# A change to a kernel

A Trainium2 kernel in Tile for eight cores. Each change is traced through the code before it is run; then its result is given, and at the end why.

## The inputs

From the reference program:

~~~python
D_MODEL = 1024
BATCH = 1
SEQ = 512
DEPTH = 1
N_HEADS = 8
HEAD_DIM = 64
V_DIM = 2 * HEAD_DIM
QK_WIDTH = N_HEADS * 2 * HEAD_DIM
ATTN_WIDTH = N_HEADS * V_DIM
Q_BLOCK = 128
SSM_WIDTH = D_MODEL // 2
SSM_GROUP = 16
SSM_GROUPS = SSM_WIDTH // SSM_GROUP
SSM_STATE = 64
DT_MIN = 1e-3
DT_MAX = 1e-1
D_FF = 4 * D_MODEL
N_BUCKETS = 32
MAX_DISTANCE = 128
EPS = 1e-6
IN_WIDTH = 2 * QK_WIDTH + ATTN_WIDTH + SSM_WIDTH + 2 * D_MODEL
SPLITS = [QK_WIDTH, 2 * QK_WIDTH, 2 * QK_WIDTH + ATTN_WIDTH,
          2 * QK_WIDTH + ATTN_WIDTH + SSM_WIDTH,
          2 * QK_WIDTH + ATTN_WIDTH + SSM_WIDTH + D_MODEL]
kernel_name = 'hybrid_diffattn_s5_gated_block'
~~~

The reference program's inputs, by name, type and shape, before any split over the cores:

~~~text
x: bfloat16 [1, 512, 1024]
g_mix: bfloat16 [1, 1024]
w_in: bfloat16 [1, 1024, 5632]
lambda_q1: bfloat16 [1, 64]
lambda_k1: bfloat16 [1, 64]
lambda_q2: bfloat16 [1, 64]
lambda_k2: bfloat16 [1, 64]
subln_g: bfloat16 [1, 128]
rel_bias: bfloat16 [32, 8]
ssm_a_re: bfloat16 [1, 32, 64]
ssm_a_im: bfloat16 [1, 32, 64]
ssm_log_dt: bfloat16 [1, 32]
ssm_b_re: bfloat16 [1, 32, 64, 16]
ssm_b_im: bfloat16 [1, 32, 64, 16]
ssm_c_re: bfloat16 [1, 32, 16, 64]
ssm_c_im: bfloat16 [1, 32, 16, 64]
ssm_d: bfloat16 [1, 512]
w_glu: bfloat16 [1, 512, 2048]
w_out: bfloat16 [1, 1024, 1024]
g_mlp: bfloat16 [1, 1024]
w1: bfloat16 [1, 1024, 4096]
w2: bfloat16 [1, 4096, 1024]
g_final: bfloat16 [1024]
~~~

## The kernel

This version passes the check below.

~~~python
import math
import ml_dtypes
import numpy as np
import concourse.bass as bass
from concourse import mybir
from concourse.masks import make_identity
AX = ("core_a", "core_b", "hbm")
BF = mybir.dt.bfloat16
F32 = mybir.dt.float32
FP16 = mybir.dt.float16
ACT = mybir.ActivationFunctionType
ALU = mybir.AluOpType
XAX = mybir.AxisListType.X
GROUPS = [list(range(8))]
EPS = 1e-6
NEG = -1e30
TWO_PI = 2.0 * math.pi
C1 = 6.28125
C2 = TWO_PI - C1
MAGIC = 12582912.0
def input_shard_spec():
    return {
        "rel_bias": (None, AX),
        "ssm_a_re": (None, AX, None),
        "ssm_a_im": (None, AX, None),
        "ssm_log_dt": (None, AX),
        "ssm_b_re": (None, AX, None, None),
        "ssm_b_im": (None, AX, None, None),
        "ssm_c_re": (None, AX, None, None),
        "ssm_c_im": (None, AX, None, None),
        "ssm_d": (None, AX),
        "w1": (None, None, AX),
        "w2": (None, AX, None),
    }
def _bucket_onehot():
    n = np.arange(384)
    rel = 255 - n
    r = np.maximum(rel, 0)
    large = 16 + (
        np.log(np.maximum(r, 1).astype(np.float32) / np.float32(16))
        / np.float32(math.log(128 / 16))
        * np.float32(16)
    ).astype(np.int32)
    large = np.minimum(large, 31)
    b = np.where(r < 16, r, large)
    oh = np.zeros((33, 384), np.float32)
    for i in range(384):
        if rel[i] >= 0:
            oh[b[i], i] = 1.0
        else:
            oh[32, i] = 1.0
    return oh.astype(ml_dtypes.bfloat16)
def _f32_consts():
    p = np.arange(128)
    c = np.zeros((128, 264), np.float32)
    c[:, 0:4] = [1, 2, 3, 4]
    c[:, 4:132] = 4 * np.arange(128)[None, :]
    c[:, 132:260] = ((p[:, None] // 8) == (p[None, :] // 8)) / 1024.0
    c[:, 260] = p // 64 == 0
    c[:, 261] = p // 64 == 1
    c[:, 262] = (p // 16) % 2 == 0
    c[:, 263] = (p // 16) % 2 == 1
    return c
def _sel_consts():
    p = np.arange(128)
    s = np.zeros((128, 8, 128), np.float32)
    for m in range(8):
        s[p, m, (p % 16) * 8 + m] = 1.0
    return s.reshape(128, 1024).astype(ml_dtypes.bfloat16)
def kernel(tc, ins, outs):
    nc = tc.nc
    out = outs[0]
    V, S, P, T, SP = nc.vector, nc.scalar, nc.gpsimd, nc.tensor, nc.sync
    oh_d = nc.inline_tensor(_bucket_onehot(), name="bucket_onehot")
    cf_d = nc.inline_tensor(_f32_consts(), name="f32_consts")
    sel_d = nc.inline_tensor(_sel_consts(), name="sel_consts")
    scr = nc.dram_tensor("toeplitz_scratch", [128, 384], BF)
    with (
        tc.sbuf_pool(name="sb", bufs=1) as sb,
        tc.sbuf_pool(name="wk", bufs=4) as wk,
        tc.psum_pool(name="ps", bufs=4) as ps,
        tc.psum_pool(name="ps2", bufs=2) as ps2,
    ):
        def bank(name, dtype=F32):
            return ps.tile([128, 512 if dtype == F32 else 1024], dtype, name=name, tag="bank")
        def pair(name):
            return ps2.tile([128, 2, 512], F32, name=name, tag="sps")
        def tile(shape, dtype, name):
            return sb.tile(shape, dtype, name=name)
        zero = tile([128, 512], BF, "zero")
        V.memset(zero[:], 0.0)
        ident = tile([128, 128], BF, "ident")
        make_identity(nc, ident[:])
        x_sb = tile([128, 4, 1024], BF, "x_sb")
        xv = ins["x"][0].rearrange("(n p) d -> p n d", p=128)
        prow = tile([1, 768], BF, "prow")
        ldt4 = tile([1, 4], BF, "ldt4")
        gm8 = tile([8, 128], BF, "gm8")
        SP.dma_start(out=x_sb[:, 0, :], in_=xv[:, 0, :])
        SP.dma_start(out=ldt4[:], in_=ins["ssm_log_dt"][:, :])
        SP.dma_start(out=prow[:, 256:512], in_=ins["ssm_a_im"][0].rearrange("g p -> (g p)").unsqueeze(0))
        SP.dma_start(out=x_sb[:, 1, :], in_=xv[:, 1, :])
        SP.dma_start(out=prow[:, 0:256], in_=ins["ssm_a_re"][0].rearrange("g p -> (g p)").unsqueeze(0))
        SP.dma_start(out=gm8[:], in_=ins["g_mix"][0].rearrange("(k p) -> k p", p=128))
        SP.dma_start(out=x_sb[:, 2, :], in_=xv[:, 2, :])
        SP.dma_start(out=x_sb[:, 3, :], in_=xv[:, 3, :])
        pid = SP.partition_id()
        w_in = ins["w_in"][0].rearrange("(k p) c -> p k c", p=128)
        def load_cols(name, base, width):
            t = tile([128, 8, width], BF, name)
            SP.dma_start(out=t[:], in_=w_in[:, :, bass.ds(pid * width + base, width)])
            return t
        wu = load_cols("wu", 3072, 64)
        wq = load_cols("wq", 0, 128)
        wkk = load_cols("wkk", 1024, 128)
        rb = tile([33, 1], BF, "rb")
        V.memset(rb[32:33, :], NEG)
        SP.dma_start(out=rb[0:32, :], in_=ins["rel_bias"][:, :])
        oh = tile([33, 384], BF, "oh")
        SP.dma_start(out=oh[:], in_=oh_d[:, :])
        wvg = tile([128, 8, 3, 128], BF, "wvg")
        for j, base in enumerate((2048, 3584, 4608)):
            SP.dma_start(out=wvg[:, :, j, :], in_=w_in[:, :, bass.ds(pid * 128 + base, 128)])
        lamr = tile([1, 4, 64], BF, "lamr")
        for j, nm_ in enumerate(["lambda_q1", "lambda_k1", "lambda_q2", "lambda_k2"]):
            SP.dma_start(out=lamr[:, j, :], in_=ins[nm_][:, :])
        dcol = tile([64, 1], BF, "dcol")
        SP.dma_start(out=dcol[:], in_=ins["ssm_d"][0].unsqueeze(1))
        sublg = tile([128, 128], BF, "sublg")
        SP.dma_start(out=sublg[:], in_=ins["subln_g"][0].partition_broadcast(128))
        gl8 = tile([16, 128], BF, "gl8")
        SP.dma_start(out=gl8[0:8, :], in_=ins["g_mlp"][0].rearrange("(k p) -> k p", p=128))
        gf8 = tile([8, 128], BF, "gf8")
        SP.dma_start(out=gf8[:], in_=ins["g_final"].rearrange("(k p) -> k p", p=128))
        cf = tile([128, 264], F32, "cf")
        P.dma_start(out=cf[:], in_=cf_d[:, :])
        b_sb = tile([128, 2, 2, 16], BF, "b_sb")
        c_sb = tile([64, 2, 64], BF, "c_sb")
        for j, bn in enumerate(["ssm_b_re", "ssm_b_im"]):
            P.dma_start(out=b_sb[:, j, :, :], in_=ins[bn][0].rearrange("(t g) p h -> (g p) t h", t=2))
        identf = tile([128, 128], F32, "identf")
        make_identity(nc, identf[:])
        for j, cn in enumerate(["ssm_c_re", "ssm_c_im"]):
            P.dma_start(out=c_sb[:, j, :], in_=ins[cn][0].rearrange("g h p -> (g h) p"))
        wglu = tile([128, 4, 2, 128], BF, "wglu")
        wglu_v = ins["w_glu"][0].rearrange("(r g h) c -> r h g c", r=8, g=4)
        for hf in range(2):
            for r in range(8):
                SP.dma_start(
                    out=wglu[r * 16:(r + 1) * 16, :, hf, :],
                    in_=wglu_v[r, :, :, bass.ds(pid * 128 + hf * 1024, 128)],
                )
        wout = tile([128, 8, 1024], BF, "wout")
        SP.dma_start(out=wout[:], in_=ins["w_out"][0].rearrange("(r c) d -> c r d", c=128))
        xo64 = tile([128, 1024], BF, "xo64")
        SP.dma_start(out=xo64[0:64, :], in_=ins["x"][0][bass.ds(pid * 64, 64), :])
        w1 = tile([128, 8, 512], BF, "w1")
        SP.dma_start(out=w1[:], in_=ins["w1"][0].rearrange("(k p) c -> p k c", p=128))
        w2 = tile([128, 4, 1024], BF, "w2")
        SP.dma_start(out=w2[:], in_=ins["w2"][0].rearrange("(k p) c -> p k c", p=128))
        sel = tile([128, 8, 128], BF, "sel")
        SP.dma_start(out=sel[:], in_=sel_d[:, :].rearrange("p (i t) -> p i t", i=8))
        one_f = tile([1, 128], F32, "one_f")
        V.memset(one_f[:], 1.0)
        one_b = tile([1, 1], BF, "one_b")
        V.memset(one_b[:], 1.0)
        epsc = tile([128, 1], F32, "epsc")
        V.memset(epsc[:], EPS)
        mhalf = tile([128, 4], F32, "mhalf")
        V.memset(mhalf[:], -0.5)
        dummy = tile([128, 1], F32, "dummy")
        lr = tile([128, 2, 5], F32, "lr")
        li = tile([128, 2, 5], F32, "li")
        V.memset(lr[:], 1.0)
        V.memset(li[:], 0.0)
        bs = tile([128, 2, 8, 64], BF, "bs")
        V.memset(bs[:], 0.0)
        cl = tile([128, 2, 2, 4, 64], BF, "cl")
        dmask = tile([128, 2, 128], F32, "dmask")
        xs = tile([128, 2, 2, 129], BF, "xs")
        P.memset(xs[:, :, :, 0:1], 0.0)
        P.memset(dmask[:], 1.0)
        P.memset(dmask[:, :, 0:1], 0.0)
        P.memset(cl[:], 0.0)
        P.memset(xo64[64:128, :], 0.0)
        def rsqrt(dst, src, n):
            V.tensor_scalar(dst, src, EPS, None, op0=ALU.add)
            P.tensor_tensor(dst, dst, mhalf[:, 0:n], op=ALU.pow)
        pre = pair("pre")
        for i in range(4):
            T.matmul(pre[:, 0, :], zero[:, 0:128], zero[:], start=True, stop=True)
        V.tensor_copy(
            prow[:, 512:768].rearrange("o (g p) -> o g p", g=4),
            ldt4[:].unsqueeze(2).broadcast_to([1, 4, 64]),
        )
        ssq = tile([128, 4], F32, "ssq")
        x2b = tile([128, 4, 1032], BF, "x2b")
        parts = [x_sb[:, i, :] for i in range(4)]
        for n in range(3):
            S.activation(x2b[:, n, 0:1024], x_sb[:, n, :], ACT.Square, scale=1.0 / 32.0, accum_out=ssq[:, n:n + 1])
        pts = [bank(f"pt{kk}", BF) for kk in range(4)]
        def xpose(n):
            for k in range(8):
                T.transpose(
                    pts[k // 2][:, (k % 2) * 512 + n * 128:(k % 2) * 512 + (n + 1) * 128],
                    x_sb[:, n, k * 128:(k + 1) * 128], ident[:],
                )
        xpose(0)
        xpose(1)
        xpose(2)
        prm = pre[:, 1, :]
        for j in range(6):
            T.matmul(prm[:, 16 + j:17 + j], prow[:, j * 128:(j + 1) * 128], one_b[:], start=True, stop=True)
        T.matmul(prm[:, 0:8], gm8[:], ident[0:8, 0:8], start=True, stop=True)
        xpose(3)
        pcol = tile([128, 3, 2], F32, "pcol")
        V.tensor_copy(pcol[:], prm[:, 16:22].rearrange("p (a t) -> p a t", a=3))
        gcol = tile([128, 8], F32, "gcol")
        V.tensor_copy(gcol[:], prm[:, 0:8])
        dt = tile([128, 2], F32, "dt")
        S.activation(dt[:], pcol[:, 2, :], ACT.Exp)
        V.scalar_tensor_tensor(
            x2b[:, 3, 0:1024], x_sb[:, 3, :], 1.0 / 1024.0, x_sb[:, 3, :], op0=ALU.mult, op1=ALU.mult,
            accum_out=ssq[:, 3:4],
        )
        rstd = tile([128, 4], F32, "rstd")
        rsqrt(rstd[:], ssq[:], 4)
        ar, ai = pcol[:, 0, :], pcol[:, 1, :]
        ard = tile([128, 2], F32, "ard")
        V.tensor_tensor(ard[:], ar, dt[:], op=ALU.mult)
        earg = tile([128, 2, 4], F32, "earg")
        V.tensor_tensor(
            earg[:], cf[:, 0:4].unsqueeze(1).broadcast_to([128, 2, 4]),
            ard[:].unsqueeze(2).broadcast_to([128, 2, 4]), op=ALU.mult,
        )
        mag = tile([128, 2, 4], F32, "mag")
        S.activation(mag[:], earg[:], ACT.Exp)
        S.activation(dummy[:], epsc[:], ACT.Sin)
        xgT = tile([128, 8, 512], BF, "xgT")
        def xg_v(k):
            V.tensor_scalar(
                xgT[:, k, :], pts[k // 2][:, (k % 2) * 512:(k % 2 + 1) * 512], gcol[:, k:k + 1], None, op0=ALU.mult
            )
        def xg_s(k):
            S.activation(
                xgT[:, k, :], pts[k // 2][:, (k % 2) * 512:(k % 2 + 1) * 512], ACT.Copy, scale=gcol[:, k:k + 1]
            )
        th = tile([128, 2], F32, "th")
        V.tensor_tensor(th[:], ai, dt[:], op=ALU.mult)
        kr = tile([128, 2], F32, "kr")
        V.tensor_scalar(kr[:], th[:], 1.0 / TWO_PI, MAGIC, op0=ALU.mult, op1=ALU.add)
        V.tensor_scalar(kr[:], kr[:], MAGIC, None, op0=ALU.subtract)
        V.scalar_tensor_tensor(th[:], kr[:], -C1, th[:], op0=ALU.mult, op1=ALU.add)
        V.scalar_tensor_tensor(th[:], kr[:], -C2, th[:], op0=ALU.mult, op1=ALU.add)
        V.tensor_scalar(th[:], th[:], 1.0 / TWO_PI, None, op0=ALU.mult)
        xg_v(0)
        xg_s(1)
        thb = th[:].unsqueeze(2)
        ans = tile([128, 2, 2, 4], F32, "ans")
        V.tensor_tensor(
            ans[:, :, 0, :], cf[:, 0:4].unsqueeze(1).broadcast_to([128, 2, 4]), thb.broadcast_to([128, 2, 4]),
            op=ALU.mult,
        )
        V.tensor_scalar(ans[:, :, 1, :], ans[:, :, 0, :], 0.25, None, op0=ALU.add)
        ansk = tile([128, 2, 2, 4], F32, "ansk")
        V.tensor_scalar(ansk[:], ans[:], MAGIC, MAGIC, op0=ALU.add, op1=ALU.subtract)
        V.tensor_tensor(ans[:], ans[:], ansk[:], op=ALU.subtract)
        scs = tile([128, 2, 2, 4], F32, "scs")
        S.activation(scs[:], ans[:], ACT.Sin, scale=TWO_PI)
        ang = tile([128, 2, 2, 128], F32, "ang")
        P.tensor_tensor(
            ang[:, :, 0, :], cf[:, 4:132].unsqueeze(1).broadcast_to([128, 2, 128]),
            thb.broadcast_to([128, 2, 128]), op=ALU.mult,
        )
        xg_v(2)
        xg_s(3)
        xg_v(4)
        rrep = tile([128, 4, 128], F32, "rrep")
        V.tensor_copy(rrep[:], rstd[:].unsqueeze(2).broadcast_to([128, 4, 128]))
        xg_v(5)
        xg_s(6)
        xg_v(7)
        pu = bank("pu")
        pq = bank("pq")
        rps = pair("rps")
        for k in range(8):
            T.matmul(pu[0:64, :], wu[:, k, :], xgT[:, k, :], start=(k == 0), stop=(k == 7))
            T.matmul(pq[:], wq[:, k, :], xgT[:, k, :], start=(k == 0), stop=(k == 7))
            if k == 4:
                for n in range(4):
                    T.transpose(rps[:, 0, n * 128:(n + 1) * 128], rrep[:, n, :], identf[:])
        rbc = tile([128, 512], F32, "rbc")
        S.copy(rbc[:], rps[:, 0, :])
        V.tensor_tensor(lr[:, :, 1:5], mag[:], scs[:, :, 1, :], op=ALU.mult)
        V.tensor_tensor(li[:, :, 1:5], mag[:], scs[:, :, 0, :], op=ALU.mult)
        den = tile([128, 2], F32, "den")
        tmp2 = tile([128, 2], F32, "tmp2")
        V.tensor_tensor(den[:], ar, ar, op=ALU.mult)
        V.tensor_tensor(tmp2[:], ai, ai, op=ALU.mult)
        V.tensor_tensor(den[:], den[:], tmp2[:], op=ALU.add)
        V.reciprocal(den[:], den[:])
        nr = tile([128, 2], F32, "nr")
        V.tensor_scalar(nr[:], lr[:, :, 1], -1.0, None, op0=ALU.add)
        ni = li[:, :, 1]
        cr = tile([128, 2], F32, "cr")
        ci = tile([128, 2], F32, "ci")
        tmp3 = tile([128, 2], F32, "tmp3")
        tmp4 = tile([128, 2], F32, "tmp4")
        V.tensor_tensor(cr[:], nr[:], ar, op=ALU.mult)
        V.tensor_tensor(tmp4[:], ni, ai, op=ALU.mult)
        V.tensor_tensor(ci[:], ni, ar, op=ALU.mult)
        V.tensor_tensor(tmp3[:], nr[:], ai, op=ALU.mult)
        V.tensor_tensor(cr[:], cr[:], tmp4[:], op=ALU.add)
        V.tensor_tensor(ci[:], ci[:], tmp3[:], op=ALU.subtract)
        V.tensor_tensor(cr[:], cr[:], den[:], op=ALU.mult)
        V.tensor_tensor(ci[:], ci[:], den[:], op=ALU.mult)
        cer = tile([128, 2, 4], F32, "cer")
        cei = tile([128, 2, 4], F32, "cei")
        tm4 = tile([128, 2, 4], F32, "tm4")
        tm5 = tile([128, 2, 4], F32, "tm5")
        crb = cr[:].unsqueeze(2).broadcast_to([128, 2, 4])
        cib = ci[:].unsqueeze(2).broadcast_to([128, 2, 4])
        V.tensor_tensor(cer[:], lr[:, :, 0:4], crb, op=ALU.mult)
        V.tensor_tensor(tm4[:], li[:, :, 0:4], cib, op=ALU.mult)
        V.tensor_tensor(cei[:], lr[:, :, 0:4], cib, op=ALU.mult)
        V.tensor_tensor(tm5[:], li[:, :, 0:4], crb, op=ALU.mult)
        V.tensor_tensor(cer[:], cer[:], tm4[:], op=ALU.subtract)
        V.tensor_tensor(cei[:], cei[:], tm5[:], op=ALU.add)
        bl = tile([128, 2, 2, 4, 16], F32, "bl")
        bt0 = tile([128, 2, 4, 16], F32, "bt0")
        bt1 = tile([128, 2, 4, 16], F32, "bt1")
        bt2 = tile([128, 2, 4, 16], F32, "bt2")
        bt3 = tile([128, 2, 4, 16], F32, "bt3")
        def bcB(j):
            return b_sb[:, j, :, :].unsqueeze(2).broadcast_to([128, 2, 4, 16])
        def bcE(t_):
            return t_[:].unsqueeze(3).broadcast_to([128, 2, 4, 16])
        P.tensor_tensor(bt1[:], bcE(cei), bcB(1), op=ALU.mult)
        V.tensor_tensor(bt0[:], bcE(cer), bcB(0), op=ALU.mult)
        V.tensor_tensor(bt2[:], bcE(cer), bcB(1), op=ALU.mult)
        V.tensor_tensor(bt3[:], bcE(cei), bcB(0), op=ALU.mult)
        V.tensor_tensor(bl[:, :, 1, :, :], bt2[:], bt3[:], op=ALU.add)
        V.tensor_tensor(bl[:, :, 0, :, :], bt0[:], bt1[:], op=ALU.subtract)
        msk = cf[:, 260:262].unsqueeze(1).unsqueeze(3).broadcast_to([128, 8, 2, 16])
        for t in range(2):
            V.tensor_tensor(
                bs[:, t, :, t * 32:(t + 1) * 32].rearrange("p a (g h) -> p a g h", g=2),
                bl[:, t, :, :, :].rearrange("p r e h -> p (r e) h").unsqueeze(2).broadcast_to([128, 8, 2, 16]),
                msk, op=ALU.mult,
            )
        uT = tile([64, 512], BF, "uT")
        V.tensor_tensor(uT[:], pu[0:64, :], rbc[0:64, :], op=ALU.mult)
        u4 = uT[:].rearrange("p (c j) -> p j c", j=4)
        P.tensor_scalar(ang[:, :, 1, :], ang[:, :, 0, :], 0.25, None, op0=ALU.add)
        dec = tile([128, 2, 2, 128], F32, "dec")
        for t in range(2):
            S.activation(dec[:, t, :, :], dmask[:], ACT.Copy, scale=mag[:, t, 3:4])
        cz = tile([64, 2, 128], BF, "cz")
        for g in range(2):
            S.activation(cz[:, :, g * 64:(g + 1) * 64], c_sb[:], ACT.Copy, scale=cf[0:64, 262 + g:263 + g])
        pkk = bank("pkk")
        for k in range(8):
            T.matmul(pkk[:], wkk[:, k, :], xgT[:, k, :], start=(k == 0), stop=(k == 7))
        pcz = bank("pcz", BF)
        for ri in range(2):
            T.transpose(pcz[:, ri * 64:(ri + 1) * 64], cz[:, ri, :], ident[0:64, 0:64])
        ct = tile([128, 2, 64], F32, "ct")
        S.copy(ct[:], pcz[:, 0:128].rearrange("p (r c) -> p r c", r=2))
        angk = tile([128, 2, 2, 128], F32, "angk")
        V.tensor_scalar(angk[:], ang[:], MAGIC, MAGIC, op0=ALU.add, op1=ALU.subtract)
        V.tensor_tensor(ang[:], ang[:], angk[:], op=ALU.subtract)
        sc = tile([128, 2, 2, 128], F32, "sc")
        S.activation(sc[:], ang[:], ACT.Sin, scale=TWO_PI)
        blT = tile([64, 2, 8, 128], BF, "blT")
        for t in range(2):
            pb = bank("pb", BF)
            for q in range(8):
                T.transpose(pb[0:64, q * 128:(q + 1) * 128], bs[:, t, q, :], ident[:])
            if t == 0:
                V.tensor_copy(blT[:, t, :, :], pb[0:64, :].rearrange("p (q s) -> p q s", q=8))
            else:
                S.copy(blT[:, t, :, :], pb[0:64, :].rearrange("p (q s) -> p q s", q=8))
        ct0 = tile([128, 2, 64], BF, "ct0")
        S.copy(ct0[:, 0, :], pcz[:, 0:64])
        S.mul(ct0[:, 1, :], pcz[:, 64:128], -1.0)
        qT = tile([128, 512], FP16, "qT")
        V.scalar_tensor_tensor(qT[:], pq[:], 0.125, rbc[:], op0=ALU.mult, op1=ALU.mult)
        rbb = tile([33, 128], BF, "rbb")
        P.tensor_copy(rbb[:], rb[:].broadcast_to([33, 128]))
        pv = pair("pv")
        T.matmul(pv[:, 0, 0:384], rbb[:], oh[:], start=True, stop=True)
        vrow = tile([128, 384], BF, "vrow")
        S.copy(vrow[:], pv[:, 0, 0:384])
        bt = tile([128, 512], BF, "bt")
        SP.dma_start(out=scr[:, :], in_=vrow[:])
        skew = bass.AP(tensor=scr, offset=127, ap=[[383, 128], [1, 256]])
        SP.dma_start(out=bt[:, 256:512], in_=skew)
        P.tensor_copy(bt[:, 0:256], vrow[:, 0:1].broadcast_to([128, 256]))
        psS = bank("psS")
        for t in range(2):
            for ri in range(2):
                o = (t * 2 + ri) * 128
                for j in range(4):
                    T.matmul(psS[:, o:o + 128], blT[:, t, ri * 4 + 3 - j, :], u4[:, j, :], start=(j == 0), stop=(j == 3))
        c1 = tile([128, 2, 4, 32], F32, "c1")
        c2 = tile([128, 2, 4, 32], F32, "c2")
        c3 = tile([128, 2, 4, 32], F32, "c3")
        c4 = tile([128, 2, 4, 32], F32, "c4")
        def bcC(ri):
            return ct[:, ri, :].rearrange("p (t c) -> p t c", t=2).unsqueeze(2).broadcast_to([128, 2, 4, 32])
        def bcL(t_):
            return t_[:, :, 1:5].unsqueeze(3).broadcast_to([128, 2, 4, 32])
        P.tensor_tensor(c1[:], bcC(0), bcL(lr), op=ALU.mult)
        P.tensor_tensor(c2[:], bcC(1), bcL(li), op=ALU.mult)
        scb = tile([128, 2, 2, 128], BF, "scb")
        S.copy(scb[:], sc[:])
        kT = tile([128, 512], FP16, "kT")
        V.tensor_tensor(kT[:], pkk[:], rbc[:], op=ALU.mult)
        sview = psS[:].rearrange("p (t r c) -> p t r c", t=2, r=2)
        cosb = sc[:, :, 1, :].unsqueeze(2).broadcast_to([128, 2, 2, 128])
        sinb = sc[:, :, 0, :].unsqueeze(2).broadcast_to([128, 2, 2, 128])
        p1 = tile([128, 2, 2, 128], F32, "p1")
        p2 = tile([128, 2, 2, 128], F32, "p2")
        V.tensor_tensor(p1[:], sview, cosb, op=ALU.mult)
        V.tensor_tensor(p2[:], sview, sinb, op=ALU.mult)
        rr = tile([128, 2, 2, 128], F32, "rr")
        P.tensor_tensor(rr[:, :, 1, :], p1[:, :, 1, :], p2[:, :, 0, :], op=ALU.subtract)
        V.tensor_tensor(rr[:, :, 0, :], p1[:, :, 0, :], p2[:, :, 1, :], op=ALU.add)
        P.tensor_tensor(c3[:], bcC(0), bcL(li), op=ALU.mult)
        P.tensor_tensor(c4[:], bcC(1), bcL(lr), op=ALU.mult)
        for t in range(2):
            P.tensor_tensor(cl[:, t, 0, :, t * 32:(t + 1) * 32], c1[:, t, :, :], c2[:, t, :, :], op=ALU.subtract)
        pk = bank("pk")
        for m in range(4):
            for t in range(2):
                for ri in range(2):
                    T.matmul(
                        pk[0:64, m * 64 + t * 32:m * 64 + (t + 1) * 32],
                        bs[:, t, ri * 4 + m, :], ct0[:, ri, t * 32:(t + 1) * 32],
                        start=(ri == 0), stop=(ri == 1),
                    )
        km = tile([64, 4, 64], BF, "km")
        dcf = tile([64, 1], F32, "dcf")
        P.tensor_copy(dcf[:], dcol[:])
        S.copy(km[:, 1:4, :], pk[0:64, 64:256].rearrange("p (m c) -> p m c", m=3))
        V.scalar_tensor_tensor(
            km[:, 0, :], identf[0:64, 0:64], dcf[:], pk[0:64, 0:64], op0=ALU.mult, op1=ALU.add
        )
        v_sb = tile([128, 4, 128], BF, "v_sb")
        tg = tile([128, 4, 2, 128], BF, "tg")
        rhalf = tile([128, 4], F32, "rhalf")
        V.tensor_scalar(rhalf[:], rstd[:], 0.5, None, op0=ALU.mult)
        def vgates(n):
            pvg = bank("pvg")
            for k in range(8):
                T.matmul(
                    pvg[:, 0:384], xgT[:, k, n * 128:(n + 1) * 128],
                    wvg[:, k, :, :].rearrange("p a c -> p (a c)"), start=(k == 0), stop=(k == 7),
                )
            S.activation(v_sb[:, n, :], pvg[:, 0:128], ACT.Copy, scale=rstd[:, n:n + 1])
            S.activation(
                tg[:, n, :, :], pvg[:, 128:384].rearrange("p (a c) -> p a c", a=2), ACT.Tanh, scale=rhalf[:, n:n + 1]
            )
        mixT = tile([128, 512], BF, "mixT")
        gyA = tile([128, 8, 256], BF, "gyA")
        ga2 = tile([128, 4, 128], BF, "ga2")
        gs8 = tile([128, 4, 128], BF, "gs8")
        def glu(i):
            pz = bank("pz")
            for g in range(4):
                a = (i // 2) * 4 + g
                T.matmul(
                    pz[:, 0:256], gyA[:, a, (i % 2) * 128:(i % 2 + 1) * 128],
                    wglu[:, g, :, :].rearrange("p a c -> p (a c)"), start=(g == 0), stop=(g == 3),
                )
            tz = wk.tile([128, 128], BF, name="tz")
            S.activation(tz[:], pz[:, 128:256], ACT.Tanh, scale=0.25)
            gz = wk.tile([128, 128], BF, name="gz")
            V.scalar_tensor_tensor(gz[:], tz[:], 1.0, pz[:, 0:128], op0=ALU.add, op1=ALU.mult)
            gz2 = tile([128, 128], BF, f"gz2_{i}")
            P.tensor_tensor(gz2[:], gz[:], gs8[:, i, :], op=ALU.mult)
            return gz2
        def scores(i):
            W = (i + 1) * 128
            sps = pair("sps")
            for m in range(2):
                T.matmul(sps[:, m, 0:W], ident[:], bt[:, 512 - W:512], start=True, stop=False)
            for m in range(2):
                T.matmul(
                    sps[:, m, 0:W], qT[m * 64:(m + 1) * 64, i * 128:(i + 1) * 128], kT[m * 64:(m + 1) * 64, 0:W],
                    start=False, stop=True,
                )
            nm = wk.tile([128, 2], F32, name="nm")
            V.tensor_reduce(nm[:], sps[:, :, 0:W], axis=XAX, op=ALU.max, negate=True)
            e_sb = wk.tile([128, 2, 512], BF, name="e_sb")
            l_sb = wk.tile([128, 2], F32, name="l_sb")
            for m in range(2):
                S.activation(
                    e_sb[:, m, 0:W], sps[:, m, 0:W], ACT.Exp, bias=nm[:, m:m + 1], accum_out=l_sb[:, m:m + 1]
                )
            return e_sb, l_sb
        def weights(i, e_sb, l_sb):
            W = (i + 1) * 128
            rl = wk.tile([128, 1], F32, name="rl")
            V.reciprocal(rl[:], l_sb[:, 1:2])
            cfac = wk.tile([128, 1], F32, name="cfac")
            V.scalar_tensor_tensor(cfac[:], l_sb[:, 0:1], rl[:], nlam[:], op0=ALU.mult, op1=ALU.mult)
            w_sb = wk.tile([128, 512], BF, name="w_sb", tag="w_sb")
            V.scalar_tensor_tensor(
                w_sb[:, 0:W], e_sb[:, 1, 0:W], cfac[:], e_sb[:, 0, 0:W], op0=ALU.mult, op1=ALU.add
            )
            epsl = wk.tile([128, 1], F32, name="epsl")
            V.scalar_tensor_tensor(epsl[:], l_sb[:, 0:1], EPS, l_sb[:, 0:1], op0=ALU.mult, op1=ALU.mult)
            pw = bank("pw", BF)
            for b in range(i + 1):
                T.transpose(pw[:, b * 128:(b + 1) * 128], w_sb[:, b * 128:(b + 1) * 128], ident[:])
            wT = wk.tile([128, 512], BF, name="wT")
            S.copy(wT[:, 0:W], pw[:, 0:W])
            po = bank("po")
            for b in range(i + 1):
                T.matmul(po[:, 0:128], wT[:, b * 128:(b + 1) * 128], v_sb[:, b, :], start=(b == 0), stop=(b == i))
            osq = wk.tile([128, 128], BF, name="osq")
            oss = wk.tile([128, 1], F32, name="oss")
            S.activation(osq[:], po[:, 0:128], ACT.Square, scale=128.0 ** -0.5, accum_out=oss[:])
            V.tensor_tensor(oss[:], oss[:], epsl[:], op=ALU.add)
            ors = wk.tile([128, 1], F32, name="ors")
            P.tensor_tensor(ors[:], oss[:], mhalf[:, 0:1], op=ALU.pow)
            return po, ors
        def mix(i, po, ors, gz2):
            ma = wk.tile([128, 128], BF, name="ma")
            V.scalar_tensor_tensor(ma[:], po[:, 0:128], ors[:], ga2[:, i, :], op0=ALU.mult, op1=ALU.mult)
            mx = wk.tile([128, 128], BF, name="mx")
            P.tensor_tensor(mx[:], ma[:], gz2[:], op=ALU.add)
            pm = bank("pm", BF)
            T.transpose(pm[:, 0:128], mx[:], ident[:])
            S.copy(mixT[:, i * 128:(i + 1) * 128], pm[:, 0:128])
        def lambda_col():
            lp = tile([1, 2, 64], F32, "lp")
            lr4 = lamr[:].rearrange("o (a b) d -> o a b d", a=2)
            V.tensor_tensor(lp[:], lr4[:, :, 0, :], lr4[:, :, 1, :], op=ALU.mult)
            ls = tile([1, 2], F32, "ls")
            V.tensor_reduce(ls[:], lp[:], axis=XAX, op=ALU.add)
            S.activation(ls[:], ls[:], ACT.Exp)
            lam = tile([1, 1], F32, "lam")
            V.tensor_tensor(lam[:], ls[:, 1:2], ls[:, 0:1], op=ALU.subtract)
            V.tensor_scalar(lam[:], lam[:], -0.2, None, op0=ALU.add)
            plam = bank("plam")
            T.matmul(plam[:, 0:1], one_f[:], lam[:], start=True, stop=True)
            T.matmul(plam[:, 8:16], gl8[0:8, :], ident[0:8, 0:8], start=True, stop=True)
            V.tensor_copy(nlam[:], plam[:, 0:1])
            V.tensor_copy(glcol[:], plam[:, 8:16])
        nlam = tile([128, 1], F32, "nlam")
        glcol = tile([128, 8], F32, "glcol")
        sg4 = tile([128, 128], BF, "sg4")
        P.tensor_scalar(sg4[:], sublg[:], 0.4, None, op0=ALU.mult)
        es, os_, gz2s = {}, {}, {}
        vgates(0)
        es[3] = scores(3)
        rs = tile([128, 2, 2, 128], BF, "rs")
        V.tensor_tensor_scan(
            rs[:].rearrange("p t r c -> p (t r c)"), dec[:].rearrange("p t r c -> p (t r c)"),
            rr[:].rearrange("p t r c -> p (t r c)"), 0.0, op0=ALU.mult, op1=ALU.add,
        )
        for t in range(2):
            V.scalar_tensor_tensor(
                cl[:, t, 1, :, t * 32:(t + 1) * 32], c3[:, t, :, :], -1.0, c4[:, t, :, :],
                op0=ALU.mult, op1=ALU.subtract,
            )
        t1 = tile([128, 2, 2, 128], BF, "t1")
        t2 = tile([128, 2, 2, 128], BF, "t2")
        V.tensor_tensor(t1[:], rs[:], scb[:, :, 1, :].unsqueeze(2).broadcast_to([128, 2, 2, 128]), op=ALU.mult)
        V.tensor_tensor(t2[:], rs[:], scb[:, :, 0, :].unsqueeze(2).broadcast_to([128, 2, 2, 128]), op=ALU.mult)
        V.tensor_tensor(xs[:, :, 0, 1:129], t1[:, :, 0, :], t2[:, :, 1, :], op=ALU.subtract)
        V.tensor_tensor(xs[:, :, 1, 1:129], t1[:, :, 1, :], t2[:, :, 0, :], op=ALU.add)
        es[2] = scores(2)
        py = bank("py")
        yv = py[:, 0:256].rearrange("p (c j) -> p j c", j=4)
        for hf in range(2):
            o = hf * 64
            first = True
            for j in range(4):
                for i in range(j + 1):
                    T.matmul(
                        yv[o:o + 64, j, :], km[:, j - i, :], u4[:, i, o:o + 64],
                        start=first, stop=False, skip_group_check=True,
                    )
                    first = False
        for hf in range(2):
            o = hf * 64
            for j in range(4):
                for t in range(2):
                    for ri in range(2):
                        T.matmul(
                            yv[o:o + 64, j, :], cl[:, t, ri, j, :], xs[:, t, ri, o:o + 64],
                            start=False, stop=(t == 1 and ri == 1), skip_group_check=True,
                        )
        ysb = tile([128, 256], F32, "ysb")
        y2 = tile([128, 256], F32, "y2")
        S.activation(y2[:], py[:, 0:256], ACT.Square, scale=math.sqrt(0.044715))
        S.copy(ysb[:], py[:, 0:256])
        V.scalar_tensor_tensor(y2[:], y2[:], 1.0, ysb[:], op0=ALU.add, op1=ALU.mult)
        yth = tile([128, 256], F32, "yth")
        S.activation(yth[:], y2[:], ACT.Tanh, scale=math.sqrt(2.0 / math.pi))
        lambda_col()
        gy = tile([128, 256], BF, "gy")
        V.scalar_tensor_tensor(gy[:], yth[:], 1.0, ysb[:], op0=ALU.add, op1=ALU.mult)
        mixR = tile([128, 8, 64], BF, "mixR")
        P.memset(x2b[:], 0.0)
        with tc.collective(replica_groups=GROUPS, shared_outs=[gyA[:], mixR[:]], sems=2) as cc:
            inc = cc.remote_dma_broadcast_einops(
                gyA[:], gy[:], remote_sem=cc.sems[0], repeat="R (a h) t -> S (R h) a t", sizes={"h": 16}
            )
            vgates(1)
            vgates(2)
            vgates(3)
            os_[3] = weights(3, *es[3])
            es[1] = scores(1)
            V.scalar_tensor_tensor(
                ga2[:], tg[:, :, 0, :], 1.0, sg4[:].unsqueeze(1).broadcast_to([128, 4, 128]),
                op0=ALU.add, op1=ALU.mult,
            )
            V.tensor_scalar(gs8[:], tg[:, :, 1, :], 0.125, 0.125, op0=ALU.mult, op1=ALU.add)
            os_[2] = weights(2, *es[2])
            es[0] = scores(0)
            cc.wait_inc(cc.sems[0], inc, acquire=[gyA[:]])
            gz2s[3] = glu(3)
            os_[1] = weights(1, *es[1])
            gz2s[2] = glu(2)
            os_[0] = weights(0, *es[0])
            gz2s[1] = glu(1)
            mix(3, *os_[3], gz2s[3])
            gz2s[0] = glu(0)
            mix(2, *os_[2], gz2s[2])
            mix(1, *os_[1], gz2s[1])
            mix(0, *os_[0], gz2s[0])
            inc = cc.remote_dma_broadcast_einops(
                mixR[:], mixT[:], remote_sem=cc.sems[1], rearrange="R p (S f) -> S p R f"
            )
            cc.wait_inc(cc.sems[1], inc, acquire=[mixR[:]])
        x2g = [tile([128, 4, 64], BF, f"x2g{h}") for h in range(2)]
        h2 = [tile([128, 8, 4, 64], BF, f"h2{h}") for h in range(2)]
        x2n = tile([128, 4, 128], F32, "x2n")
        r2 = tile([128, 4], F32, "r2")
        fo = [tile([128, 128], BF, f"fo{j}") for j in range(4)]
        fall = [tile([128, 8, 128], BF, f"fall{j}") for j in range(4)]
        precv = [tile([128, 1024], BF, f"precv{i}") for i in range(4)]
        ov = out[0].rearrange("(r j t) (m f) -> j (t m) r f", r=8, j=4, f=128)
        gfin = tile([128, 128], F32, "gfin")
        e8 = tile([8, 16, 8], BF, "e8")
        with tc.collective(
            replica_groups=GROUPS, shared_outs=[t_[:] for t_ in h2 + precv + fall], sems=10
        ) as cc:
            for h in range(2):
                px = bank("px")
                for m in range(4 * h, 4 * h + 4):
                    o = (m % 4) * 64
                    for r in range(8):
                        T.matmul(px[:, o:o + 64], wout[:, r, m * 128:(m + 1) * 128], mixR[:, r, :],
                                 start=(r == 0), stop=False)
                    T.matmul(px[:, o:o + 64], xo64[:, m * 128:(m + 1) * 128], ident[:, 0:64],
                             start=False, stop=True)
                V.tensor_tensor(
                    x2g[h][:], px[:, 0:256].rearrange("p (m f) -> p m f", m=4),
                    glcol[:, 4 * h:4 * h + 4].unsqueeze(2).broadcast_to([128, 4, 64]), op=ALU.mult,
                )
                for j in range(4):
                    S.copy(
                        x2b[:, j, :].rearrange("p (m x) -> p m x", x=129)[:, 4 * h:4 * h + 4, 0:128:8],
                        px[:, 0:256].rearrange("p (m j t) -> p m j t", m=4, j=4)[:, :, j, :],
                    )
                inc = cc.remote_dma_broadcast_einops(
                    h2[h][:], x2g[h][:], remote_sem=cc.sems[h], repeat="R p m f -> S p R m f"
                )
                cc.wait_inc(cc.sems[h], inc, acquire=[h2[h][:]])
            pn = pair("pn")
            for j in range(4):
                for m in range(8):
                    T.matmul(pn[:, 0, j * 128:(j + 1) * 128], x2b[:, j, m * 128:(m + 1) * 128], ident[:],
                             start=(m == 0), stop=(m == 7))
            V.tensor_copy(x2n[:], pn[:, 0, :].rearrange("p (j f) -> p j f", j=4))
            s2 = tile([128, 4], F32, "s2")
            for j in range(4):
                sq2 = wk.tile([128, 128], BF, name="sq2", tag="osq")
                S.activation(sq2[:], x2n[:, j, :], ACT.Square, accum_out=s2[:, j:j + 1])
            S.activation(dummy[:], epsc[:], ACT.Sqrt)
            hT = tile([128, 4, 512], BF, "hT")
            phs = [bank(f"ph{t4}") for t4 in range(4)]
            for h in range(2):
                for t4 in range(4):
                    for m in range(4):
                        T.matmul(phs[t4][:].rearrange("p (r f) -> p r f", r=8),
                                 w1[:, 4 * h + m, t4 * 128:(t4 + 1) * 128], h2[h][:, :, m, :],
                                 start=(h == 0 and m == 0), stop=(h == 1 and m == 3))
                    if h == 1:
                        hr = wk.tile([128, 512], BF, name="hr", tag="w_sb")
                        S.activation(hr[:], phs[t4][:], ACT.Relu)
                        hrv = hr[:].rearrange("p (r i f) -> p r i f", r=8, i=4)
                        V.tensor_tensor(
                            hT[:, t4, :].rearrange("p (i r f) -> p r i f", i=4, r=8), hrv, hrv, op=ALU.mult
                        )
                if h == 0:
                    T.matmul(pn[:, 1, 0:4], cf[:, 132:260], s2[:], start=True, stop=True)
                    V.tensor_scalar(r2[:], pn[:, 1, 0:4], EPS, None, op0=ALU.add)
                    V.reciprocal(r2[:], r2[:])
                    V.tensor_copy(e8[:], ident[0:8, 0:8].unsqueeze(1).broadcast_to([8, 16, 8]))
                    T.matmul(pn[:, 1, 8:136], e8[:].rearrange("p t m -> p (t m)"), gf8[:], start=True, stop=True)
                    V.tensor_copy(gfin[:], pn[:, 1, 8:136])
            def w2_half(i, hf):
                pw2 = bank("pw2")
                for t4 in range(4):
                    T.matmul(pw2[:], hT[:, t4, i * 128:(i + 1) * 128], w2[:, t4, hf * 512:(hf + 1) * 512],
                             start=(t4 == 0), stop=(t4 == 3))
                if hf == 0:
                    S.copy(parts[i][:, 0:512], pw2[:])
                else:
                    V.tensor_copy(parts[i][:, 512:768], pw2[:, 0:256])
                    S.copy(parts[i][:, 768:1024], pw2[:, 256:512])
            def send(i):
                inc = cc.remote_dma_broadcast_einops(
                    precv[i][:], parts[i], remote_sem=cc.sems[2 + i], rearrange="R (S p) f -> S (R p) f"
                )
                cc.wait_inc(cc.sems[2 + i], inc, acquire=[precv[i][:]])
            fin = {}
            def finish_a(j):
                pf = pair("pf")
                for m in range(8):
                    T.matmul(pf[:, 0, 0:128], sel[:, m, :], precv[j][:, m * 128:(m + 1) * 128],
                             start=(m == 0), stop=(m == 7))
                x3 = wk.tile([128, 128], F32, name="x3")
                V.scalar_tensor_tensor(x3[:], pf[:, 0, 0:128], r2[:, j:j + 1], x2n[:, j, :], op0=ALU.mult, op1=ALU.add)
                sq3 = wk.tile([128, 128], BF, name="sq3", tag="osq")
                s3 = wk.tile([128, 1], F32, name="s3")
                S.activation(sq3[:], x3[:], ACT.Square, accum_out=s3[:])
                fin[j] = pf, x3, s3
            def finish_b(j):
                pf, x3, s3 = fin[j]
                T.matmul(pf[:, 1, 0:1], cf[:, 132:260], s3[:], start=True, stop=True)
                r3 = wk.tile([128, 1], F32, name="r3")
                S.activation(r3[:], pf[:, 1, 0:1], ACT.Sqrt, bias=epsc[:])
                V.reciprocal(r3[:], r3[:])
                V.scalar_tensor_tensor(fo[j][:], x3[:], r3[:], gfin[:], op0=ALU.mult, op1=ALU.mult)
                inc = cc.remote_dma_broadcast_einops(
                    fall[j][:], fo[j][:], remote_sem=cc.sems[6 + j], repeat="R p f -> S p R f"
                )
                cc.wait_inc(cc.sems[6 + j], inc, acquire=[fall[j][:]])
                SP.dma_start(out=ov[j], in_=fall[j][:])
            w2_half(0, 0)
            w2_half(0, 1)
            send(0)
            w2_half(1, 0)
            w2_half(1, 1)
            send(1)
            w2_half(2, 0)
            finish_a(0)
            w2_half(2, 1)
            send(2)
            finish_b(0)
            w2_half(3, 0)
            finish_a(1)
            w2_half(3, 1)
            send(3)
            finish_b(1)
            finish_a(2)
            finish_b(2)
            finish_a(3)
            finish_b(3)
~~~

## The check

Each version is built for the chip and then run in the instruction-level simulator with its race detector on. The run must end, and the outputs must be finite and agree with the reference within bounds. A version can fail by a data race, a semaphore race, a deadlock, NaN or inf, wrong values, a read of memory that it has not written, or a refusal by the build. The simulator fills memory that was never written with NaN and refuses most reads of bytes that still belong to an earlier tile. Tile gives a tile its slot at its first write; tiles of one tag take their slots in the order in which the code first writes them, while other ready work may be reordered; a deadlock over slots is found when the kernel is built.

## Change 1, to the kernel above

~~~diff
--- before.py
+++ after.py
@@ -9,6 +9,7 @@
 F32 = mybir.dt.float32
 FP16 = mybir.dt.float16
 ACT = mybir.ActivationFunctionType
+ET = mybir.EngineType
 ALU = mybir.AluOpType
 XAX = mybir.AxisListType.X
 GROUPS = [list(range(8))]
@@ -80,6 +81,7 @@
         tc.sbuf_pool(name="wk", bufs=4) as wk,
         tc.psum_pool(name="ps", bufs=4) as ps,
         tc.psum_pool(name="ps2", bufs=2) as ps2,
+        tc.manual_schedule(engines={ET.PE, ET.Activation, ET.DVE, ET.Pool, ET.SP}),
     ):
         def bank(name, dtype=F32):
             return ps.tile([128, 512 if dtype == F32 else 1024], dtype, name=name, tag="bank")
@@ -516,6 +518,8 @@
                 T.transpose(pw[:, b * 128:(b + 1) * 128], w_sb[:, b * 128:(b + 1) * 128], ident[:])
             wT = wk.tile([128, 512], BF, name="wT")
             S.copy(wT[:, 0:W], pw[:, 0:W])
+            return wT, epsl
+        def values(i, wT, epsl):
             po = bank("po")
             for b in range(i + 1):
                 T.matmul(po[:, 0:128], wT[:, b * 128:(b + 1) * 128], v_sb[:, b, :], start=(b == 0), stop=(b == i))
@@ -531,6 +535,8 @@
             V.scalar_tensor_tensor(ma[:], po[:, 0:128], ors[:], ga2[:, i, :], op0=ALU.mult, op1=ALU.mult)
             mx = wk.tile([128, 128], BF, name="mx")
             P.tensor_tensor(mx[:], ma[:], gz2[:], op=ALU.add)
+            return mx
+        def mix_out(i, mx):
             pm = bank("pm", BF)
             T.transpose(pm[:, 0:128], mx[:], ident[:])
             S.copy(mixT[:, i * 128:(i + 1) * 128], pm[:, 0:128])
@@ -613,26 +619,35 @@
             vgates(1)
             vgates(2)
             vgates(3)
-            os_[3] = weights(3, *es[3])
+            ws, mxs = {}, {}
+            ws[3] = weights(3, *es[3])
             es[1] = scores(1)
+            ws[2] = weights(2, *es[2])
             V.scalar_tensor_tensor(
                 ga2[:], tg[:, :, 0, :], 1.0, sg4[:].unsqueeze(1).broadcast_to([128, 4, 128]),
                 op0=ALU.add, op1=ALU.mult,
             )
             V.tensor_scalar(gs8[:], tg[:, :, 1, :], 0.125, 0.125, op0=ALU.mult, op1=ALU.add)
-            os_[2] = weights(2, *es[2])
+            os_[3] = values(3, *ws[3])
             es[0] = scores(0)
             cc.wait_inc(cc.sems[0], inc, acquire=[gyA[:]])
             gz2s[3] = glu(3)
-            os_[1] = weights(1, *es[1])
+            os_[2] = values(2, *ws[2])
+            ws[1] = weights(1, *es[1])
+            mxs[3] = mix(3, *os_[3], gz2s[3])
             gz2s[2] = glu(2)
-            os_[0] = weights(0, *es[0])
+            os_[1] = values(1, *ws[1])
+            ws[0] = weights(0, *es[0])
+            mxs[2] = mix(2, *os_[2], gz2s[2])
+            mix_out(3, mxs[3])
             gz2s[1] = glu(1)
-            mix(3, *os_[3], gz2s[3])
+            os_[0] = values(0, *ws[0])
+            mxs[1] = mix(1, *os_[1], gz2s[1])
+            mix_out(2, mxs[2])
             gz2s[0] = glu(0)
-            mix(2, *os_[2], gz2s[2])
-            mix(1, *os_[1], gz2s[1])
-            mix(0, *os_[0], gz2s[0])
+            mxs[0] = mix(0, *os_[0], gz2s[0])
+            mix_out(1, mxs[1])
+            mix_out(0, mxs[0])
             inc = cc.remote_dma_broadcast_einops(
                 mixR[:], mixT[:], remote_sem=cc.sems[1], rearrange="R p (S f) -> S p R f"
             )
~~~

### Trace

**1. The diff, hunk by hunk.**
- Import: `ET = mybir.EngineType`. A Python name only.
- Context: `tc.manual_schedule(engines={ET.PE, ET.Activation, ET.DVE, ET.Pool, ET.SP})`, entered after the four pools. It touches the order of every instruction on five engines.
- `weights` ends with `return wT, epsl`; the new `values(i, wT, epsl)` allocates `po` (tag "bank"), `osq`, `oss`, `ors`.
- `mix` ends with `return mx`; the new `mix_out(i, mx)` allocates `pm` (tag "bank") and writes `mixT`.
- First collective: calls reordered, with dictionaries `ws` and `mxs`. Tags touched: bank, sps, e_sb, w_sb, wT, epsl, mx and the small wk tags. No tile shape, semaphore or remote DMA changes.

**2. Names and tuples.** `weights(3, *es[3])` receives `e_sb, l_sb`. `values(3, *ws[3])` receives `wT, epsl`, and its body uses `po`, `osq`, `oss`, `ors`, `mhalf`, `v_sb`, all in scope. `values` keeps the old `return po, ors`, so `mix(3, *os_[3], gz2s[3])` fits `mix(i, po, ors, gz2)`. `mix_out(3, mxs[3])` gets the bf16 `mx`. Each of 3, 2, 1, 0 runs through weights, values, glu, mix and mix_out exactly once. The names `PE`, `Activation`, `DVE`, `Pool` and `SP` agree with the engine names in the Trainium skill's overview, apart from the fuller spelling of ACT. The body of `manual_schedule` is not printed; its name and arguments say that the five engines keep the order of the code.

**3. Can written order deadlock on "bank" (4 slots) before attention?** A deadlock needs a first write whose free slot depends on a reader written later. A slot deadlock needs a first write whose free slot depends on a use of the holder that is not written before it.
- `pt0..pt3`: 4 live, from `xpose(0)`. Their last reads are `xg_v(0)` to `xg_v(7)`, all written before the matmuls into `pu` and `pq`.
- `pu`, `pq`: 2. `pu` ends at `uT`, which stands before `pkk` is written.
- `pkk`, `pcz` with `pq`: 3.
- `pb` for t=0: 4 (`pq`, `pkk`, `pcz`, `pb`). Its `V.tensor_copy` into `blT` is written before the transposes of t=1, so the second `pb` takes that slot: 4 again.
- `ct0` ends `pcz`, `qT` ends `pq`; then `psS` with `pkk` is 2. `kT` ends `pkk`; `p1` and `p2` end `psS`; then `pk` alone, ended by `km`.
- `pvg` for n=0 is 1; `py` ends at `S.copy(ysb[:], ...)`, before `plam`.

The peak is 4, and every release stands ahead of the write that needs it.

**4. The same question in the rewritten collective.**
- `vgates(1..3)`: one `pvg` each, read by two activations before the next is needed.
- `weights(3)`: `pw`, ended by `S.copy(wT...)`. `weights(2)`: the same.
- `values(3)`: `po3` stays live. `glu(3)`: `pz` makes 2, ended by `gz`.
- `values(2)`: `po3, po2`. `weights(1)`: `pw` makes 3, then ends. `mix(3)` reads `po3` for the last time in `ma`: 1 live.
- `glu(2)`: 2. `values(1)`: `po2, po1`. `weights(0)`: 3. `mix(2)` ends `po2`. `mix_out(3)`: `pm` with `po1`, 2.
- `glu(1)`: 2. `values(0)`: `po1, po0`. `mix(1)` ends `po1`. `mix_out(2)`: 2. `glu(0)`: 2. `mix(0)` ends `po0`; the last two `pm` tiles follow.

The peak is 3 of 4. Splitting `values` from `weights` does not lengthen any `pw`.

**5. Second collective, banks and pairs.** `px` of h=0 and h=1 are read before `phs`. The four `phs` tiles fill all 4 slots; each is freed by its `ACT.Relu`, and the first `pw2` is written only after that loop. For the pair tag (2 slots): `pre` ends at `gcol`, `rps` at `rbc`, `pv` at `vrow`. Each `sps` ends at its two Exp reads. `pn` ends at `gfin`. Then `pf0` is live from `finish_a(0)` to `finish_b(0)`, written before `finish_a(1)`; `pf1` ends in `finish_b(1)` before `finish_a(2)`. At most 2. No cycle.

**6. SBUF ring tags, 4 slots.** `e_sb` and `l_sb` each have four allocations, one per i, hence a slot each; the delayed readers cost nothing. `wT`, `epsl`, `ma`, `mx`, `rl`, `cfac`, `oss`, `ors`, `tz`, `gz` also have four each. `w_sb` has four, then four `hr` tiles written long after the transposes. The tag `osq` has four `osq`, four `sq2`, four `sq3`; these outputs have no later reader. `mx` of 3 is held across `glu(2)`, `values(1)`, `weights(0)` and `mix(2)`, which opens only the second `mx`. It closes.

**7. Is every read written earlier in code order?** In order execution this matters on each queue.
- `nlam`: `V.tensor_copy(nlam[:], plam[:, 0:1])` in `lambda_col()`, before the collective and so before `weights(3)`.
- `values(3)` reads `v_sb[:, 0..3, :]`; `vgates(0)` to `vgates(3)` stand ahead of it.
- `ga2` and `gs8` need all of `tg`; they follow `vgates(3)`. `mix(3)` and `glu(3)` come after them.
- `gyA` is read in `glu(3)`, after `cc.wait_inc(cc.sems[0], inc, acquire=[gyA[:]])`.
- `mixT` is sent after `mix_out(0, mxs[0])`; columns 3, 2, 1, 0 of 128 have all been written by then.

**8. Do cross-engine orders form a loop?** All dependencies point backwards in one common code order, and each queue follows that order, so the earliest unfinished instruction always has its inputs. Example: V runs `gz` of `glu(3)` before `weights(1)`'s reciprocal. `gz` needs `tz` on ACT and `pz` on PE, and neither is behind a V instruction written later. On SP the store to `scr` waits for `vrow`; what `vrow` needs, `rb` and `oh`, was loaded earlier on SP. The read `skew` follows the store. The Trainium skill's DMA page warns that one queue does not order a read after a write, so a completion wait is needed; these two lines and their tracked dependency are unchanged.

**9. Can eight cores block each other?** Every core runs the same order: `gy` is sent before `sems[0]` is waited for, and `mixT` before `sems[1]`. In the second collective each wait stands after its own send: h=0, h=1, then sends 0 to 3 and `fo[j]` in a common order. A queue stopped at a wait has already issued its contribution, and no contribution to wait n depends on a step after wait n. Each phase has its own entry of `cc.sems`, 2 then 10. The engine carrying the ready signals is unprinted.

**10. PSUM accumulation under the fixed order.** Could a `start=True` clear a group still open in the same bank and quadrant? In `py`, halves `o=0` and `o=64` use different quadrants, and each has one `start=first`; the order of the code is the order needed, first matmul first. The `rps` transposes in the middle of the `pu`/`pq` loop are in another bank. `pn[:, 1, ...]` is another bank than `pn[:, 0, ...]` and than `phs`. The Trainium skill's PSUM page limits the clearing to the bank and quadrants written, so none is damaged.

**11. Weighing.** The arithmetic is unchanged, and no slot count exceeds its pool. The riskiest access is the held `po` beside `pw` and `pz`; `mix(3, ...)` closes it by freeing `po3` before `glu(2)` allocates. The remaining doubt is the unprinted behaviour of `manual_schedule` together with the collective's own instructions. A pass is forecast.

Verdict before the run: it passes the check (chance of passing: 80 in 100).

### Result

The version passed the check.

## Why change 1 passed

A near version deadlocked:

~~~text
concourse.bass_interp.DeadlockException: Deadlock detected!
Tile pz_822 (needed by I-823, InstMatmult from kernel.py::474) is waiting for a slot of tag 'bank' of pool 'ps' (bufs=4); all of that tag's slots are held by po_698, po_736, po_782, po_814.
If the tiles on a line above must be live at the same time, raise bufs= for their tag or give some of them another tag.
Core 0, ins I-824, InstMatmult from kernel.py::474 deadlocked waiting for instruction I-823, InstMatmult from kernel.py::474 to start in instruction I-824
Core 0, ins I-825, InstMatmult from kernel.py::474 deadlocked waiting for instruction I-824, InstMatmult from kernel.py::474 to start in instruction I-825
[cut]
~~~

From that version to this one (the hunks that bear on the fault; 2 others are left out):

~~~diff
--- before.py
+++ after.py
@@ -519,4 +519,6 @@
             wT = wk.tile([128, 512], BF, name="wT")
             S.copy(wT[:, 0:W], pw[:, 0:W])
+            return wT, epsl
+        def values(i, wT, epsl):
             po = bank("po")
             for b in range(i + 1):
@@ -623,17 +629,24 @@
             )
             V.tensor_scalar(gs8[:], tg[:, :, 1, :], 0.125, 0.125, op0=ALU.mult, op1=ALU.add)
-            os_[2] = weights(2, *es[2])
+            os_[3] = values(3, *ws[3])
             es[0] = scores(0)
             cc.wait_inc(cc.sems[0], inc, acquire=[gyA[:]])
             gz2s[3] = glu(3)
-            os_[1] = weights(1, *es[1])
+            os_[2] = values(2, *ws[2])
+            ws[1] = weights(1, *es[1])
+            mxs[3] = mix(3, *os_[3], gz2s[3])
             gz2s[2] = glu(2)
-            os_[0] = weights(0, *es[0])
+            os_[1] = values(1, *ws[1])
+            ws[0] = weights(0, *es[0])
+            mxs[2] = mix(2, *os_[2], gz2s[2])
+            mix_out(3, mxs[3])
             gz2s[1] = glu(1)
-            mix(3, *os_[3], gz2s[3])
+            os_[0] = values(0, *ws[0])
+            mxs[1] = mix(1, *os_[1], gz2s[1])
+            mix_out(2, mxs[2])
             gz2s[0] = glu(0)
-            mix(2, *os_[2], gz2s[2])
-            mix(1, *os_[1], gz2s[1])
-            mix(0, *os_[0], gz2s[0])
+            mxs[0] = mix(0, *os_[0], gz2s[0])
+            mix_out(1, mxs[1])
+            mix_out(0, mxs[0])
             inc = cc.remote_dma_broadcast_einops(
                 mixR[:], mixT[:], remote_sem=cc.sems[1], rearrange="R p (S f) -> S p R f"
~~~

The place most likely to break was the `"bank"` tag with 4 slots. It holds because `mxs[3] = mix(3, *os_[3], gz2s[3])` now stands before `glu(2)`, and `mix(2, ...)` before `glu(1)`: the read of `po` in `ma` gives the slot back before the next `pz` needs one. Counted in code order, the first collective peaks at 3: `po3`, `po2` and the `pw` of `weights(1)`; later `po2`, `po1` and the `pw` of `weights(0)`.

In the near version `weights` wrote `po` itself and every `mix` stood after `glu(1)`. Its order reaches four live `po` tiles after `weights(0)`, and `glu(1)` then needs a fifth slot. The message says exactly that: `pz_822` waits while `po_698`, `po_736`, `po_782`, `po_814` hold all slots. The release of `po3`, the `ma` of `mix(3)`, is written after the `gz` of `glu(1)` on the Vector queue, which needs that `pz`.

The deciding rule comes from the message: live tiles of a tag must fit `bufs=4`. That `manual_schedule` keeps written order is likely; its body is not printed. The kernel before change 1 had the near version's call order but no `manual_schedule`, so a ready `ma` could be moved ahead of `glu(1)`.

On a chip. No chip run of this version is shown, and a pass in the simulator leaves that open.

The trace in hindsight. Step 4 decided it: its peak of 3 of 4, with `mix(3)` ending `po3` before `glu(2)`, recounts correctly. Step 3, "Their last reads are `xg_v(0)` to `xg_v(7)`": `k` = 1, 3 and 6 are read by `xg_s`; the releases still precede `pu`. Step 9, "A queue stopped at a wait": `cc.wait_inc` only declares a coming count and holds no queue; the `glu(3)` matmul that reads `gyA` is what waits. Step 2 infers the effect of `manual_schedule` from its name, and step 9 leaves the engine of the ready signals open. The pass settles in the simulator that neither made this version fail.

To carry over. When a change makes Tile keep the written order, count the live tiles of each tag at every first write, and check that the reader that frees a slot stands ahead of the write that needs it.
